# A change to a kernel

A Trainium2 kernel in raw Bass. Each change is traced through the code before it is run; then its result is given, and at the end why.

## The inputs

From the reference program:

~~~python
D_MODEL = 2048
BATCH = 1
SEQ = 256
DEPTH = 2
DEC_BATCH = 8
DEC_SEQ = 8
PAST_LEN = 2048
PAGE_SIZE = 128
W_GLA = 3 * D_MODEL // 8
W_LRU = 3 * D_MODEL // 8
W_RET = D_MODEL - W_GLA - W_LRU
H_GLA = 4
DV_GLA = W_GLA // H_GLA
DK_GLA = DV_GLA // 2
GLA_RANK = 16
GLA_TAU = 16.0
H_LRU = 8
BLK_LRU = W_LRU // H_LRU
LRU_CONV = 4
LRU_C = 8.0
H_RET = 4
DK_RET = W_RET // H_RET
DV_RET = W_RET // H_RET
ROPE_BASE = 10000.0
D_FF = 5632
FFN_CONV = 3
CHUNK = 64
EPS = 1e-6
IN_SIZES = (H_GLA * DK_GLA, H_GLA * DK_GLA, W_GLA, GLA_RANK, W_GLA, W_LRU, W_LRU, W_RET, W_RET, W_RET, W_RET)
N_IN = sum(IN_SIZES)
kernel_name = "hymba_gla_rglru_retention_convffn_step"
~~~

The reference program's inputs, by name, type and shape:

~~~text
x_prompt: float32 [1, 256, 2048]
x_sample: float32 [8, 8, 2048]
state_gla: float32 [2, 8, 4, 96, 192]
state_ret: float32 [2, 8, 4, 128, 128]
state_lru: float32 [2, 8, 768]
state_lru_conv: float32 [2, 8, 3, 768]
state_ffn_conv: float32 [2, 8, 2, 11264]
c_prompt: float32 [1, 2048]
c_sample: float32 [8, 2048]
norm1_g: float32 [2, 2048]
norm2_g: float32 [2, 2048]
final_g: float32 [2048]
w_ada: float32 [2, 2048, 12288]
b_ada: float32 [2, 12288]
w_in: float32 [2, 2048, 5904]
gla_w_alpha: float32 [2, 16, 384]
gla_b_alpha: float32 [2, 384]
gla_norm_g: float32 [2, 768]
lru_conv_w: float32 [2, 4, 768]
lru_conv_b: float32 [2, 768]
lru_w_a: float32 [2, 8, 96, 96]
lru_b_a: float32 [2, 768]
lru_w_x: float32 [2, 8, 96, 96]
lru_b_x: float32 [2, 768]
lru_lambda: float32 [2, 768]
ret_norm_g: float32 [2, 512]
w_out: float32 [2, 2048, 2048]
ffn_w_up: float32 [2, 2048, 11264]
ffn_conv_w: float32 [2, 3, 11264]
ffn_conv_b: float32 [2, 11264]
ffn_w_down: float32 [2, 5632, 2048]
~~~

## The kernel

This version passes the check below. Parts that the changes do not touch are left out, as marked.

~~~python
import concourse.bass as bass
from concourse import mybir
from concourse.alu_op_type import AluOpType as ALU
from contextlib import ExitStack
import math
D = 2048
DEPTH = 2
SEQ = 256
NS, TS = 8, 8
T = SEQ + NS * TS
W3 = 768
WR = 512
# ... lines 13 to 18 left out
P = 128
KC = D // P
NB_FF = 2 * D_FF // P
EPS = 1e-6
QSCALE = DK ** -0.5
SP = slice(0, SEQ)
# ... lines 25 to 36 stand in the diff
G_OUT = 200
G_UP, G_DOWN = [], []
_g = G_OUT + 64
# ... lines 40 to 45 left out
C_N1, C_N2, C_BADA = 0, 16, 32
C_GN, C_CW, C_CB, C_BA, C_BX, C_LAM, C_RN, C_FG, C_AL = 128, 134, 158, 164, 170, 176, 182, 186, 202
C_FF = 256
SH1, SC1, GA1, SH2, SC2, GA2 = (16 * i for i in range(6))
LEVELS = (64, 32, 16, 8, 4, 2, 1, 0)
def gla_segments(h):
    if h % 2 == 0:
        return [(h // 2 * 3, 0, 128, 0), (h // 2 * 3 + 1, 0, 64, 128)]
# ... lines 54 to 60 stand in the diff
        lay += [f"kvs{h}_{i}" for i in range(4)]
    lay += ["hs"] + [f"bc{j}" for j in range(6)]
    lay += ["lcv", "lco0", "lco1"] + [f"gate{g}_{j}" for j in range(6) for g in range(2)] + ["lho0", "lho1"]
    lay += [f"rvt{t}" for t in range(3)]
# ... lines 65 to 70 stand in the diff
    for part, names in enumerate((pro, lay, epi)):
        for i, name in enumerate(names):
            b = i % 4
# ... lines 74 to 83 stand in the diff
        spot = [base]
        def at(name, shape, dt, offset):
            return nc.alloc_sbuf_tensor_at(name, shape, dt, offset=offset)
# ... lines 87 to 94 left out
        m_at = spot[0]
        MH = new("MH", [P, KC, T], f32r)
        ML = new("ML", [P, KC, T], f32r)
        RAW = new("RAW", [P, 4, 4, 256], f32)
# ... lines 99 to 103 left out
        PAR = new("PAR", [P, 608], f32)
        MOD = new("MOD", [P, 96, 9], f32)
        CACT = new("CACT", [P, KC, 9], f32)
# ... lines 107 to 118 left out
        SEL = CST[0:64, 296:304]
        BLK = T * 4
        STG = at("STG", [P, 7, 128], f32, z_at)
# ... lines 122 to 127 stand in the diff
        DE = at("DE", [DK, H, T], f32, m_at + 14336)
        QP = at("QP", [DK, 2, T], f32, m_at + 19456)
        KP = at("KP", [DK, 2, T], f32, m_at + 22016)
        LA2 = at("LA2", [DK, H, T], f32, m_at + 19456)
# ... lines 132 to 170 left out
        OUTF = at("OUTF", [18, 2, 512], f32, z_at + 12 * BLK)
        YO = at("YO", [P, 3, D], f32, m_at)
        PS = ctx.enter_context(nc.psum_tensor("PS", [P, 8, 512], f32))
        def sem(name):
# ... lines 175 to 180 stand in the diff
        pair_free = [sem("pair_free0"), sem("pair_free1")]
        job_done = sem("job_done")
        bank_free = [sem(f"bank_free{i}") for i in range(4)]
# ... lines 184 to 264 left out
        def bank(name):
            return PS[:, 4 + JOB[name][2], :]
        def freed(name):
# ... lines 268 to 282 stand in the diff
            Q_DOWN.append(q + 2 * n)
            q += 2 * n + 8
        assert q == PANELS
# ... lines 286 to 288 left out
        w_ada, w_in, w_out = rows2(I["w_ada"]), rows2(I["w_in"]), rows2(I["w_out"])
        w_up, w_down = rows2(I["ffn_w_up"]), rows2(I["ffn_w_down"])
        @block.sync
        def _(sp):
            def load(s, src, width=256):
                sp.dma_start(RAW[:, s, :, 0:width], src).then_inc(raw_loaded[s], 16)
            def unit(l, m, s, src, width=256):
                sp.wait_ge(split_ready, l * GRANULES + 2 * m + 2)
                load(s, src, width)
            def block_of(w, row, col, width=256):
                return w[bass.ds(row, 512), bass.ds(col, width)].rearrange("(c p) n -> p c n", p=P)
            with sp.Fori(0, DEPTH) as l:
# ... lines 301 to 312 stand in the diff
                        unit(l, i * 4 + u, u, block_of(w_in, l * D + 512 * u, i * 192, 192), 192)
                n0 = 16
                for col, width in ((768, 256), (1024, 256), (1280, 256), (1552, 256), (1536, RANK)):
                    for u in range(4):
                        unit(l, n0 + u, u, block_of(w_in, l * D + 512 * u, col, width), width)
                    n0 += 4
                with sp.Fori(0, 16) as i:
# ... lines 320 to 326 stand in the diff
                first = 0
                for n, k in zip(PARTS, DOWN_K):
                    with sp.Fori(0, n) as i:
# ... lines 330 to 343 left out
        def _(pool):
# ... lines 345 to 354 left out
            with pool.Fori(0, DEPTH) as l:
# ... lines 356 to 409 left out
                pool.dma_start(SLC[:], I["state_lru_conv"].rearrange("l b k w -> (l b k) w")[bass.ds(l * 24, 24), :]).then_inc(lru_in, 16)
                pool.dma_start(SLH[:], I["state_lru"].rearrange("l b w -> (l b) w")[bass.ds(l * 8, 8), :]).then_inc(lru_in, 16)
                hold(lru_rows, l * 2 + 1)
                pool.dma_start(O["lconv_p"].rearrange("l b k w -> (l b k) w")[bass.ds(l * 3, 3), :], OLC[0:3, :]).then_inc(lru_out, 16)
                pool.dma_start(O["lconv_s"].rearrange("l b k w -> (l b k) w")[bass.ds(l * 24, 24), :], OLC[3:27, :]).then_inc(lru_out, 16)
                hold(lru_rows, l * 2 + 2)
                pool.dma_start(O["lru_p"].rearrange("l b w -> (l b) w")[bass.ds(l, 1), :], OLH[0:1, :]).then_inc(lru_out, 16)
                pool.dma_start(O["lru_s"].rearrange("l b w -> (l b) w")[bass.ds(l * 8, 8), :], OLH[1:9, :]).then_inc(lru_out, 16)
# ... lines 418 to 445 left out
        def _(act):
            A = nc.scalar.activation
            def drain():
                nc.scalar.drain()
            def signal(s, n=1):
                nc.scalar.drain().then_inc(s, n)
            def his(l, rounds, first, n=8):
                for g in range(first, first + n):
                    s, half, value = loaded(l, rounds, g)
                    if half == 0:
# ... lines 456 to 462 stand in the diff
                    src = src.rearrange("p (a b) -> p a b", a=out.shape[1])
                return A(out, src, func, **kw)
            def squares(l, n, src, ready, value):
                act.wait_ge(ready, value)
# ... lines 467 to 470 left out
            def hn_his(l, n):
                with act.Fori(0, KC // 2) as i:
                    act.wait_ge(hn_f32, l * 32 + 16 * n + i * 2 + 2)
                    for j in range(2):
                        A(HH[:, bass.ds(i * 2 + j, 1)], TMP[:, j:j + 1], ACT.Copy).then_inc(hn_hi, 1)
            act.wait_ge(job_done, job_value("c", 0))
            A(CACT[:], bank("c")[:, 0:144].rearrange("p (k s) -> p k s", k=KC), ACT.Silu).then_inc(freed("c"), 1)
# ... lines 478 to 483 stand in the diff
                    for j in range(2):
                        his(l, i * 2 + j, LOOK)
                        act.wait_ge(split_used, panel_used(l, i * 16 + 8 * j + 8))
                        A(Z[0:DK, bass.ds(i * 4 + 2 * j, 2), :], PS[0:DK, 2 * j:2 * j + 2, 0:T], ACT.Copy).then_inc(pair_free[j], 1)
                for j in range(4):
                    his(l, 0, G_V + 8 * j + LOOK)
                    act.wait_ge(split_used, panel_used(l, G_V + 8 * j + 8))
                    pr = j % 2
                    A(Z[:, 8 + 2 * j:10 + 2 * j, :], PS[:, 2 * pr:2 * pr + 2, 0:T], ACT.Copy).then_inc(pair_free[pr], 1)
                his(l, 0, G_GLR + LOOK)
                take("glr", l, TMP[0:RANK, 0, :], (0, T), slice(0, RANK)).then_inc(freed("glr"), 1)
                signal(glr_ready)
                with act.Fori(0, 8) as i:
                    for j in range(2):
                        his(l, i * 2 + j, G_REST + LOOK)
                        act.wait_ge(split_used, panel_used(l, i * 16 + G_REST + 8 * j + 8))
                        A(Z[:, bass.ds(i * 4 + (16 + 2 * j), 2), :], PS[:, 2 * j:2 * j + 2, 0:T], ACT.Copy).then_inc(pair_free[j], 1)
# ... lines 501 to 510 left out
                for t, (_, n) in enumerate(tiles):
                    take(f"vt{t}_0", l, VTM[0:n, t, 0:512], (0, 512), slice(0, n)).then_inc(freed(f"vt{t}_0"), 1)
                    take(f"vt{t}_1", l, VTM[0:n, t, 512:768], (0, 256), slice(0, n)).then_inc(freed(f"vt{t}_1"), 1)
                signal(v_ready)
                for h in range(H):
                    for k in range(7):
                        n = T if LEVELS[k] <= 4 else SEQ
                        act.wait_ge(diff_ready, l * 32 + (8 * h + k + 1))
# ... lines 519 to 524 stand in the diff
                    A(EB[:, h % 2, 0:2], BC[:, h, 127:256:128], ACT.Exp)
                    A(EB[:, h % 2, 2:10], BC[:, h, 263:320:8], ACT.Exp)
                    signal(decay_ready)
                    take(f"kt{h}", l, KTM[:, 0:2, :], (0, 192))
                    take(f"kt{h}", l, KTM[0:64, 2, :], (192, 288), slice(0, 64)).then_inc(freed(f"kt{h}"), 1)
                    signal(ktm_ready)
                    take(f"kv{h}_0", l, ST[:, 8, :], (0, DV), slice(0, DK)).then_inc(freed(f"kv{h}_0"), 1)
                    signal(s1_ready)
                    for i, (tile, r0, n, _) in enumerate(gla_segments(h)):
                        take(f"o{h}_{i}", l, Z[r0:r0 + n, 8 + tile, :], (0, T), slice(r0, r0 + n)).then_inc(freed(f"o{h}_{i}"), 1)
# ... lines 535 to 542 stand in the diff
                A(XE[:, :, 3:259], Z[:, 20:26, SP], ACT.Copy)
                A(XE[:, :, 259:347].rearrange("p j (b k) -> p j b k", k=11)[:, :, :, 3:11],
                  Z[:, 20:26, SS].rearrange("p j (b k) -> p j b k", k=TS), ACT.Copy)
                signal(xe_ready)
# ... lines 547 to 551 left out
                take("lco0", l, OLC[:, 0:512], (0, 512), slice(0, 27)).then_inc(freed("lco0"), 1)
                take("lco1", l, OLC[:, 512:768], (0, 256), slice(0, 27)).then_inc(freed("lco1"), 1)
                signal(lru_rows)
                for j in range(6):
                    for g, (dst, c) in enumerate(((GR, C_BA), (GI, C_BX))):
                        take(f"gate{g}_{j}", l, dst[:, j, :], (0, T), func=ACT.Sigmoid,
                             bias=PAR[:, c + j:c + j + 1]).then_inc(freed(f"gate{g}_{j}"), 1)
# ... lines 559 to 566 left out
                take("lho0", l, OLH[:, 0:512], (0, 512), slice(0, 9)).then_inc(freed("lho0"), 1)
                take("lho1", l, OLH[:, 512:768], (0, 256), slice(0, 9)).then_inc(freed("lho1"), 1)
# ... lines 569 to 571 left out
                A(MH[:, 6:12, :], GR[:], ACT.Copy).then_inc(mix_hi, 1)
# ... lines 573 to 579 left out
                for t, (_, n) in enumerate(tiles):
                    take(f"rvt{t}", l, RVT[0:n, t, :], (0, 512), slice(0, n)).then_inc(freed(f"rvt{t}"), 1)
                signal(v_ready)
                act.wait_ge(rtab_in, l * 80 + 80)
                for h in range(H):
                    take(f"rkt{h}", l, RKT[:, 0:2, :], (0, 256), scale=KD[:, 0, h:h + 1])
                    take(f"rkt{h}", l, RKT[0:64, 2, :], (256, 384), slice(0, 64),
                         scale=KD[0:64, 1, h:h + 1]).then_inc(freed(f"rkt{h}"), 1)
                    signal(ktm_ready)
                    take(f"rkv{h}_0", l, RST[:, 8, :], (0, DR)).then_inc(freed(f"rkv{h}_0"), 1)
                    signal(s1_ready)
                    take(f"ro{h}", l, Z[:, 40 + h, :], (0, T)).then_inc(freed(f"ro{h}"), 1)
# ... lines 592 to 601 stand in the diff
                hn_his(l, 1)
                first = 0
                for p, (n, k) in enumerate(zip(PARTS, DOWN_K)):
                    with act.Fori(0, n) as i:
                        for side in range(2):
                            his(l, i * 2 + side, G_UP[p] + LOOK)
                            if side:
                                act.wait_ge(conv_done, l * 44 + i * 2 + (2 * first + 3))
                                A(YC[:, 0:2, 0:336], YC[:, 0:2, 0:336], ACT.Silu).then_inc(silu_done, 1)
                            act.wait_ge(split_used, panel_used(l, i * 16 + (G_UP[p] + 8 * side + 8)))
                            act.wait_ge(conv_done, l * 44 + i * 2 + (2 * first + side + 1))
                            A(EXT[:, 2 * side:2 * side + 2, 2:258], PS[:, 2 * side:2 * side + 2, SP], ACT.Copy)
                            A(EXT[:, 2 * side:2 * side + 2, 258:338].rearrange("p j (b k) -> p j b k", k=10)[:, :, :, 2:10],
                              PS[:, 2 * side:2 * side + 2, SS].rearrange("p j (b k) -> p j b k", k=TS), ACT.Copy).then_inc(pair_free[side], 1)
                            signal(ext_ready)
                        act.wait_ge(hid_f32, l * 22 + i + (first + 1))
                        A(MH[:, bass.ds(i * 2, 2), :], HF[:], ACT.Copy).then_inc(hid_hi, 1)
# ... lines 619 to 621 left out
                    else:
                        job = 0
                        for q in range(8):
                            his(l, 0, G_DOWN[p] + 6 * q + LOOK, 6 if q < 7 else 2)
                            for _ in range(3 if q < 6 else 2):
                                if job >= 2:
                                    act.wait_ge(rows_out[job % 2], l * 352 + 32 * (job // 2))
                                take(f"xo{job}", l, OUTF[:, job % 2, :], (0, 512), slice(0, 18)).then_inc(freed(f"xo{job}"), 1)
# ... lines 630 to 639 left out
            for t, (_, n) in enumerate(tiles):
                for k in range(4):
                    take(f"y{t}_{k}", 0, YO[0:n, t, 512 * k:512 * k + 512], (0, 512), slice(0, n)).then_inc(freed(f"y{t}_{k}"), 1)
                signal(y_rows)
        @block.vector
        def _(dve):
            V = nc.vector
            HHf, MHf = HH[:].bitcast(f32), MH[:].bitcast(f32)
            def drain():
                V.drain()
            def signal(s, n=1):
                V.drain().then_inc(s, n)
            def los(l, rounds, first, n=8):
                for g in range(first, first + n):
                    s, half, _ = loaded(l, rounds, g)
                    dve.wait_ge(hi_ready, l * GRANULES + rounds * 8 + (g + 1))
                    V.tensor_tensor(WLO[:, g % 4], RAW[:, s, half:half + 2, :], WHI[:, g % 4].bitcast(f32),
                                    ALU.subtract).then_inc(split_ready, 1)
            def job_wait(name, l):
                dve.wait_ge(job_done, job_value(name, l))
            def rms(l, n, name, count):
                job_wait(name, l)
                V.tensor_scalar(RS[:], bank(name)[:, 0:T], 1.0 / D, EPS, ALU.mult, ALU.add).then_inc(freed(name), 1)
# ... lines 663 to 666 left out
            def apply_norm(l, n, sc, sh):
                with dve.Fori(0, KC // 2) as i:
# ... lines 669 to 679 left out
                    V.tensor_tensor(tmp, tmp, b.unsqueeze(3).broadcast_to([P, 2, NS, TS]), ALU.add)
                    signal(hn_f32, 2)
                    for j in range(2):
                        dve.wait_ge(hn_hi, l * 32 + 16 * n + i * 2 + (j + 1))
# ... lines 684 to 689 stand in the diff
                drain()
                dve.wait_ge(split_used, value)
                for j in range(2):
                    x = X[:, bass.ds(i * 2 + j, 1), SP]
# ... lines 694 to 697 left out
                V.drain().then_inc(pair_free[pr], 1)
# ... lines 699 to 704 left out
            for t, (tok, n) in enumerate(tiles):
                for k in range(4):
                    job_wait(f"x{t}_{k}", 0)
                    V.tensor_copy(X[:, 4 * k:4 * k + 4, tok],
                                  bank(f"x{t}_{k}").rearrange("p (j t) -> p j t", j=4)[:, :, 0:n]).then_inc(freed(f"x{t}_{k}"), 1)
            signal(x_new)
            dve.wait_ge(consts_in, 32)
            with dve.Fori(0, DEPTH) as l:
                drain()
                for i, (c, n, np_) in enumerate(((0, 128, P), (128, 74, P), (256, 88, P), (344, 88, P), (432, 88, P),
                                                (520, 88, P), (C_AL, 4, DK))):
                    job_wait(f"par{i}", l)
# ... lines 717 to 732 stand in the diff
                with dve.Fori(0, 4) as i:
                    los(l, i, LOOK)
                for j in range(4):
# ... lines 736 to 739 left out
                for h in range(H):
                    job_wait(f"alpha{h}", l)
                    V.tensor_scalar(DE[:, h, :], bank(f"alpha{h}")[0:DK, 0:T], PAR[0:DK, C_AL + h:C_AL + h + 1], None,
                                    ALU.add).then_inc(freed(f"alpha{h}"), 1)
# ... lines 744 to 754 left out
                for h in range(H):
                    s = h % 2
                    V.memset(ATT[:, s, :], 0.0)
                    def diff(k):
                        hs, n = LEVELS[k], T if LEVELS[k] <= 4 else SEQ
# ... lines 760 to 763 left out
                    def pick(k):
                        n = 320 if LEVELS[k] <= 4 else SEQ
                        job_wait(f"lev{h}_{k}", l)
# ... lines 767 to 773 left out
                        op.then_inc(freed(f"lev{h}_{k}"), 1)
# ... lines 775 to 798 left out
                    V.tensor_tensor(KTMM[:], KTM[0:64, 2:3, :].broadcast_to([64, NS, DK]),
                                    SEL.unsqueeze(2).broadcast_to([64, NS, DK]), ALU.mult).then_inc(ktmm_ready, 1)
                    dve.wait_ge(state_in, l * 128 + 16 * (h + 1))
                    job_wait(f"kv{h}_1", l)
                    V.scalar_tensor_tensor(ST[:, 9, :], ST[:, 8, :], EB[:, s, 1:2], bank(f"kv{h}_1")[0:DK, 0:DV],
                                           ALU.mult, ALU.add).then_inc(freed(f"kv{h}_1"), 1)
                    for i in range(4):
                        job_wait(f"kvs{h}_{i}", l)
# ... lines 807 to 810 left out
                        op.then_inc(freed(f"kvs{h}_{i}"), 1)
                    signal(state_new)
                def head_norm(n, name, bcs, width, c, z0, gate, count):
                    job_wait(name, l)
                    V.tensor_scalar(TMP[0:H, 1, :], bank(name)[0:H, 0:T], 1.0 / width, EPS, ALU.mult, ALU.add).then_inc(freed(name), 1)
# ... lines 816 to 833 left out
                V.tensor_copy(H0[:], bank("lcv")[:, 144:192].rearrange("p (j b) -> p j b", j=6)).then_inc(freed("lcv"), 1)
# ... lines 835 to 861 left out
                V.tensor_tensor(GR[:], GR[:], C8[:, 2, :].unsqueeze(2).broadcast_to([P, 6, T]), ALU.mult).then_inc(la_ready, 1)
# ... lines 863 to 867 left out
                V.scalar_tensor_tensor(GR[:], AA[:], 1.0, GR[:], ALU.add, ALU.mult).then_inc(em_ready, 1)
# ... lines 869 to 896 left out
                for h in range(H):
                    s = h % 2
                    V.tensor_tensor(RQE[:, s, :], Z[:, 32 + h, :], QD[:, h, :], ALU.mult)
                    job_wait(f"rqk{h}", l)
# ... lines 901 to 903 left out
                    V.tensor_tensor(RAT[0:64, s, SS], b[0:64, SS], RD[0:64, h, 128:192], ALU.mult).then_inc(freed(f"rqk{h}"), 1)
                    signal(att_ready)
                    dve.wait_ge(ktm_ready, l * 8 + (h + 5))
                    V.tensor_tensor(RKM[:], RKT[0:64, 2:3, :].broadcast_to([64, NS, DR]),
                                    SEL.unsqueeze(2).broadcast_to([64, NS, DR]), ALU.mult).then_inc(ktmm_ready, 1)
                    dve.wait_ge(state_in, l * 128 + 16 * (h + 5))
                    g = math.exp(128 * math.log1p(-2.0 ** (-5 - h))), math.exp(TS * math.log1p(-2.0 ** (-5 - h)))
                    job_wait(f"rkv{h}_1", l)
                    V.scalar_tensor_tensor(RST[:, 9, :], RST[:, 8, :], g[0], bank(f"rkv{h}_1")[:, 0:DR],
                                           ALU.mult, ALU.add).then_inc(freed(f"rkv{h}_1"), 1)
                    for i in range(2):
                        job_wait(f"rkvs{h}_{i}", l)
                        st = RST[:, 4 * i:4 * i + 4, :]
                        V.scalar_tensor_tensor(st, st, g[1], bank(f"rkvs{h}_{i}").rearrange("p (a b) -> p a b", a=4),
                                               ALU.mult, ALU.add).then_inc(freed(f"rkvs{h}_{i}"), 1)
                    signal(state_new)
                dve.wait_ge(gates_ready, l * 3 + 3)
# ... lines 921 to 926 stand in the diff
                    for _ in range(3 if q < 6 else 2):
                        job_wait(f"hist{job}", l)
                        V.tensor_copy(HIST[:, 4 * job:4 * job + 4, :],
                                      bank(f"hist{job}")[:, 0:64].rearrange("p (a b) -> p a b", a=4)).then_inc(freed(f"hist{job}"), 1)
# ... lines 931 to 936 left out
                first = 0
                for p, (n, k) in enumerate(zip(PARTS, DOWN_K)):
                    with dve.Fori(0, n) as i:
                        for side in range(2):
# ... lines 941 to 947 left out
                            dve.wait_ge(ext_ready, l * 44 + i * 2 + (2 * first + side + 1))
# ... lines 949 to 959 left out
                        dve.wait_ge(silu_done, l * 22 + i + (first + 1))
# ... lines 961 to 964 left out
                        dve.wait_ge(hid_hi, l * 22 + i + (first + 1))
                        V.tensor_tensor(ML[:, bass.ds(i * 2, 2), :], HF[:], MHf[:, bass.ds(i * 2, 2), :], ALU.subtract).then_inc(hid_ready, 1)
# ... lines 967 to 976 left out
            job_wait("ssf", 0)
            V.tensor_scalar(RS[:], bank("ssf")[:, 0:T], 1.0 / D, EPS, ALU.mult, ALU.add).then_inc(freed("ssf"), 1)
# ... lines 979 to 982 left out
            for k in range(KC):
                V.scalar_tensor_tensor(SQ[:, k, :], X[:, k, :], PAR[:, C_FG + k:C_FG + k + 1], RS[:], ALU.mult, ALU.mult).then_inc(hn_f32, 1)
        @block.tensor
        def _(pe):
            def mm(out, w, x, start, stop):
                return nc.tensor.matmul(out, w, x, start=start, stop=stop)
            def more(out, w, x):
                return nc.tensor.matmul(out, w, x, start=False, stop=True, skip_group_check=True)
            def begin(name, l):
                pe.wait_ge(freed(name), bank_value(name, l))
                return bank(name)
            def granules(l, rounds, first, k0, pr, act_h, act_l, widths, last, n, ready=None, out=None):
                for g in range(n):
# ... lines 996 to 998 left out
                    pe.wait_ge(split_ready, l * GRANULES + rounds * 8 + (first + g + 9))
# ... lines 1000 to 1014 left out
            def panel(l, rounds, first, pr, free, act_h, act_l, widths=FULL, n=8, ready=None):
                pe.wait_ge(pair_free[pr], free)
                granules(l, rounds, first, 0, pr, act_h, act_l, widths, 2 * n - 1, n, ready)
            def ones_sum(name, l, value):
                b = begin(name, l)
                for k in range(KC):
                    if k % 4 == 0:
# ... lines 1022 to 1027 stand in the diff
                for out, src in pieces:
                    op = nc.tensor.transpose(out, src, IDENT[0:src.shape[0], 0:src.shape[0]])
                op.then_inc(job_done, 1)
# ... lines 1031 to 1038 left out
            pe.wait_ge(c_ready, 1)
            with pe.Fori(0, DEPTH) as l:
                pe.wait_ge(params_in, l * 272 + 272)
# ... lines 1042 to 1057 stand in the diff
                    for j in range(2):
                        panel(l, i * 2 + j, 0, j, pair_value(l, Q_QK // 2 + i), HH, HL, ((0, DK), (DK, DK)), ready=hn1)
                for j in range(4):
                    panel(l, 0, G_V + 8 * j, j % 2, pair_value(l, (Q_V + j) // 2), HH, HL)
                begin("glr", l)
                granules(l, 0, G_GLR, 0, 0, HH, HL, ((0, 128),), KC - 1, 8, out=bank("glr"))
                with pe.Fori(0, 8) as i:
                    for j in range(2):
# ... lines 1066 to 1081 stand in the diff
                            q, kk = QP[:, k % 2, :], KP[:, k % 2, :]
                        else:
                            q, kk = Z[0:DK, h, :], Z[0:DK, 4 + h, :]
# ... lines 1085 to 1093 stand in the diff
                    pe.wait_ge(ktm_ready, l * 8 + (h + 1))
                    b = begin(f"kv{h}_0", l)
                    mm(b[0:DK, 0:DV], KTM[:, 0, :], VTM[:, 0, v0:v0 + DV], True, True).then_inc(job_done, 1)
                    pe.wait_ge(att_ready, l * 8 + (h + 1))
# ... lines 1098 to 1103 stand in the diff
                        mm(b[:, 128:256], VTM[:, 1, v], ATT[:, s, 128:256], True, False)
                        mm(b[:, 128:256], ST[:, 8, c:c + m], QP[:, 1, 128:256], False, True)
                        mm(b[:, 256:320], VTM[0:64, 2, v], ATT[0:64, s, 256:320], True, True)
                        for e in range(NS):
# ... lines 1108 to 1121 stand in the diff
                    op = mm(b[0:H, 0:T], HIND[:, j, :], Z[:, j, :], j == 0, j == 5)
# ... lines 1123 to 1146 stand in the diff
                        for i, (k, c, r, w) in enumerate(parts):
                            args = b[r:r + w, 0:T], GW[g][:, q + k, c:c + w], XC[:, q + k, :]
                            op = more(*args) if i else mm(*args, True, True)
# ... lines 1150 to 1175 stand in the diff
                    b = begin(f"ro{h}", l)
                    mm(b[:, 0:128], RVT[:, 0, v], RAT[:, s, 0:128], True, True)
                    mm(b[:, 128:256], RVT[:, 1, v], RAT[:, s, 128:256], True, False)
                    mm(b[:, 128:256], RST[:, 8, :], RQE[:, s, 128:256], False, True)
                    mm(b[:, 256:320], RVT[0:64, 2, v], RAT[0:64, s, 256:320], True, True)
                    for e in range(NS):
# ... lines 1182 to 1195 stand in the diff
                    op = mm(b[0:H, 0:T], RIND[:, j, :], Z[:, 36 + j, :], j == 0, j == 3)
# ... lines 1197 to 1204 stand in the diff
                    panel(l, 0, G_OUT + 8 * q, q % 2, pair_value(l, (Q_OUT + q) // 2), MH, ML)
                    if q == 0:
                        pe.wait_ge(hist_in, l * 16 + 16)
# ... lines 1208 to 1215 left out
                first = 0
                for p, (n, k) in enumerate(zip(PARTS, DOWN_K)):
# ... lines 1218 to 1222 left out
                    def hidden(k):
                        pe.wait_ge(hid_ready, l * 22 + (first - n + k // 2))
# ... lines 1225 to 1237 left out
            pe.wait_ge(hn_f32, DEPTH * 32 + KC)
# ... lines 1239 to 1246 left out
PAST = 2048
# ... lines 1248 to 1251 left out
def constants():
# ... lines 1253 to 1266 left out
    for k, hs in enumerate(LEVELS):
# ... lines 1268 to 1276 left out
    pos = np.concatenate([np.arange(SEQ), PAST + np.tile(np.arange(TS), NS)]).astype(np.float32)
# ... lines 1278 to 1296 left out
def kernel(**inputs):
# ... lines 1298 to 1303 left out
    I = {n: nc.dram_tensor(f"in_{n}", a.shape, mybir.dt.from_np(a.dtype), kind="ExternalInput").ap() for n, a in arrays.items()}
# ... lines 1305 to 1308 left out
~~~

## The check

Each version is built for the chip and then run in the instruction-level simulator with its race detector on. The run must end, and the outputs must be finite and agree with the reference within bounds. A version can fail by a data race, a semaphore race, a deadlock, NaN or inf, wrong values, a read of memory that it has not written, or a refusal by the build. The simulator fills memory that was never written with NaN and refuses most reads of bytes that still belong to an earlier tile.

## Change 1, to the kernel above

~~~diff
--- before.py
+++ after.py
@@ -25,12 +25,15 @@
 SS = slice(SEQ, T)
 ADA_PANELS = 6 * D // 256
 ADA_UNITS = 4 * ADA_PANELS
+ADA_FIRST = ADA_PANELS // 3
+ADA_LATE = 4 * (ADA_PANELS - ADA_FIRST)
 W_IN_UNITS = 4 * 25
 PARTS = (8, 8, 6)
 DOWN_K = (4, 4, 3)
 MAIN_UNITS = W_IN_UNITS + 32 + sum(8 * n for n in PARTS) + sum(8 * k for k in DOWN_K)
 UNITS = ADA_UNITS + MAIN_UNITS
 GRANULES = 2 * MAIN_UNITS
+LATE_AT = W_IN_UNITS + 2
 PANELS = ADA_PANELS + 24 + 8 + 2 * sum(PARTS) + 24
 LOOK = 4
 G_QK, G_V, G_GLR, G_REST = 0, 32, 64, 72
@@ -54,7 +57,7 @@
     return [(h // 2 * 3 + 1, 64, 64, 0), (h // 2 * 3 + 2, 0, 128, 64)]
 def psum_jobs():
     pro = ["c"] + [f"x{t}_{k}" for t in range(3) for k in range(4)]
-    lay = [f"par{i}" for i in range(7)] + ["ss1", "glr"]
+    lay = [f"par{i}" for i in range(7)] + ["ss1", "mod0", "glr"]
     lay += [f"alpha{h}" for h in range(H)] + [f"vt{t}_{k}" for t in range(3) for k in range(2)]
     for h in range(H):
         lay += [f"lev{h}_{i}" for i in range(8)] + [f"kt{h}", f"kv{h}_0", f"o{h}_0", f"o{h}_1", f"kv{h}_1"]
@@ -65,6 +68,7 @@
     for h in range(H):
         lay += [f"rqk{h}", f"rkt{h}", f"rkv{h}_0", f"ro{h}", f"rkv{h}_1", f"rkvs{h}_0", f"rkvs{h}_1"]
     lay += ["rhs"] + [f"rbc{j}" for j in range(4)]
+    lay += ["mod1", "mod2"]
     lay += [f"hist{j}" for j in range(22)] + ["ss2"] + [f"xo{j}" for j in range(22)]
     epi = ["ssf"] + [f"y{t}_{k}" for t in range(3) for k in range(4)]
     table, per_bank = {}, [[0] * 4, [0] * 4, [0] * 4]
@@ -74,10 +78,15 @@
             table[name] = (part, i, b, per_bank[part][b])
             per_bank[part][b] += 1
     return table, [len(pro), len(lay)], per_bank
+def late_units(names):
+    first = list(names).index("alpha0") + 1
+    return {name: v for v, name in enumerate(list(names)[first:first + ADA_LATE])}
 def build(nc, I, O):
     f32, f32r, u8 = mybir.dt.float32, mybir.dt.float32r, mybir.dt.uint8
     ACT = mybir.ActivationFunctionType
     JOB, NJOB, NBANK = psum_jobs()
+    LATE = late_units(JOB)
+    assert JOB["mod1"][1] > JOB[list(LATE)[-1]][1]
     ctx = ExitStack()
     with ctx:
         base = (nc.sbuf_base + 31) // 32 * 32
@@ -122,6 +131,8 @@
         XIN = at("XIN", [P, 3, D], f32, z_at + 8 * BLK)
         CIN = at("CIN", [9, D], f32, z_at + 28 * BLK)
         SQ = at("SQ", [P, KC, T], f32, z_at + 16 * BLK)
+        ROWS = at("ROWS", [9, ADA_LATE // 4 * 256], f32, m_at - 2 * KC * BLK)
+        assert ADA_LATE // 4 * 256 * 4 <= 2 * KC * BLK
         VTM = at("VTM", [P, 3, W3], f32, m_at)
         MSK = at("MSK", [P, 8, 192], f32, m_at)
         BC = at("BC", [DK, H, T], f32, m_at + 9216)
@@ -175,6 +186,7 @@
             return ctx.enter_context(nc.semaphore(name))
         raw_loaded = [sem(f"raw_loaded{i}") for i in range(4)]
         ada_used = sem("ada_used")
+        rows_mod = sem("rows_mod")
         hi_ready = sem("hi_ready")
         split_ready = sem("split_ready")
         split_used = sem("split_used")
@@ -268,15 +280,17 @@
             return bank_free[JOB[name][2]]
         def loaded(l, rounds, g):
             u = g // 2
-            return u % 4, g % 2 * 2, (l * (UNITS // 4) + rounds + ((ADA_UNITS + u) // 4 + 1)) * 16
+            pos = 4 * ADA_FIRST + u + (ADA_LATE if u >= LATE_AT else 0)
+            return u % 4, g % 2 * 2, (l * (UNITS // 4) + rounds + (pos // 4 + 1)) * 16
         def panel_used(l, g_end):
             return l * GRANULES + g_end + LOOK
         def pair_value(l, k):
             return l * (PANELS // 2) + k + 1
-        Q_QK = ADA_PANELS
+        Q_QK = ADA_FIRST
         Q_V = Q_QK + 4
         Q_REST = Q_V + 4
-        Q_OUT = Q_REST + 16
+        Q_LATE = Q_REST + 16
+        Q_OUT = Q_LATE + ADA_LATE // 4
         Q_UP, Q_DOWN, q = [], [], Q_OUT + 8
         for n in PARTS:
             Q_UP.append(q)
@@ -301,12 +315,12 @@
                 for u in range(4):
                     sp.wait_ge(split_ready, l * GRANULES + 2 * u + 2)
                     load(u, block_of(w_ada, l * D + 512 * u, 0))
-                with sp.Fori(1, ADA_PANELS) as i:
+                with sp.Fori(1, ADA_FIRST) as i:
                     for u in range(4):
                         sp.wait_ge(ada_used, l * ADA_UNITS + i * 4 + (u - 3))
                         load(u, block_of(w_ada, l * D + 512 * u, i * 256))
                 for u in range(4):
-                    sp.wait_ge(ada_used, l * ADA_UNITS + (ADA_UNITS - 3 + u))
+                    sp.wait_ge(ada_used, l * ADA_UNITS + (4 * ADA_FIRST - 3 + u))
                     load(u, block_of(w_in, l * D + 512 * u, 0, 192), 192)
                 with sp.Fori(1, 4) as i:
                     for u in range(4):
@@ -320,7 +334,21 @@
                     for u in range(4):
                         unit(l, i * 4 + n0 + u, u, block_of(w_in, l * D + 512 * u, i * 256 + 1808))
                 n0 += 64
-                with sp.Fori(0, 8) as i:
+                for u in range(2):
+                    unit(l, n0 + u, u, block_of(w_out, l * D + 512 * u, 0))
+                for u in range(4):
+                    sp.wait_ge(split_ready, l * GRANULES + 2 * (LATE_AT + u) + 2)
+                    load((2 + u) % 4, block_of(w_ada, l * D + 512 * u, 256 * ADA_FIRST))
+                with sp.Fori(1, ADA_LATE // 4) as i:
+                    for u in range(4):
+                        sp.wait_ge(ada_used, l * ADA_UNITS + i * 4 + (4 * ADA_FIRST - 3 + u))
+                        load((2 + u) % 4, block_of(w_ada, l * D + 512 * u, i * 256 + 256 * ADA_FIRST))
+                for u in range(2, 6):
+                    sp.wait_ge(ada_used, l * ADA_UNITS + (ADA_UNITS - 5 + u))
+                    load(u % 4, block_of(w_out, l * D + 512 * (u % 4), u // 4 * 256))
+                for u in range(6, 8):
+                    unit(l, n0 + u, u % 4, block_of(w_out, l * D + 512 * (u % 4), 256))
+                with sp.Fori(2, 8) as i:
                     for u in range(4):
                         unit(l, i * 4 + n0 + u, u, block_of(w_out, l * D + 512 * u, i * 256))
                 n0 += 32
@@ -456,7 +484,15 @@
                         act.wait_ge(raw_loaded[s], value)
                     act.wait_ge(split_used, l * GRANULES + rounds * 8 + (g + 1))
                     A(WHI[:, g % 4], RAW[:, s, half:half + 2, :], ACT.Copy).then_inc(hi_ready, 1)
+            late = [0]
+            def late_rows(l, name):
+                while 4 * late[0] + 3 <= LATE.get(name, -1 if late[0] == 0 else ADA_LATE - 1 if JOB[name][1] > JOB["rqk3"][1] else -1):
+                    q = late[0]
+                    act.wait_ge(ada_used, l * ADA_UNITS + 4 * (ADA_FIRST + q + 1))
+                    A(ROWS[:, 256 * q:256 * q + 256], PS[0:9, q % 2 * 2, 0:256], ACT.Copy).then_inc(pair_free[q % 2], 1)
+                    late[0] += 1
             def take(name, l, out, cols, rows=slice(0, P), func=ACT.Copy, **kw):
+                late_rows(l, name)
                 act.wait_ge(job_done, job_value(name, l))
                 src = bank(name)[rows, cols[0]:cols[1]]
                 if len(out.shape) == 3:
@@ -478,6 +514,11 @@
             signal(c_ready)
             with act.Fori(0, DEPTH) as l:
                 squares(l, 0, X, x_new, l * 24 + 1)
+                with act.Fori(0, ADA_FIRST // 2) as i:
+                    for j in range(2):
+                        act.wait_ge(ada_used, l * ADA_UNITS + i * 8 + (4 * j + 4))
+                        A(ROWS[:, bass.ds(i * 512 + 256 * j, 256)], PS[0:9, 2 * j, 0:256], ACT.Copy).then_inc(pair_free[j], 1)
+                signal(rows_mod)
                 his(l, 0, 0, LOOK)
                 hn_his(l, 0)
                 with act.Fori(0, 2) as i:
@@ -519,6 +560,8 @@
                         A(DE[:, k % 2, 0:n], DE[:, k % 2, 0:n], ACT.Abs)
                         drain()
                         A(DE[:, k % 2, 0:n], DE[:, k % 2, 0:n], ACT.Exp, scale=-1.0).then_inc(decay_ready, 1)
+                        if k:
+                            late_rows(l, f"lev{h}_{k - 1}")
                     act.wait_ge(diff_ready, l * 32 + (8 * h + 8))
                     A(DE[:, 2, :], DE[:, 2, :], ACT.Exp)
                     A(DE[:, 3, :], BC[:, h, :], ACT.Exp)
@@ -535,8 +578,10 @@
                 drain()
                 A(Z[:, 0:6, :], Z[:, 8:14, :], ACT.Square).then_inc(osq_ready, 1)
                 A(Z[:, 14:20, :], Z[:, 14:20, :], ACT.Silu).then_inc(gates_ready, 1)
+                late_rows(l, "hs")
                 act.wait_ge(hms_ready, l * 2 + 1)
                 A(TMP[0:H, 1, :], TMP[0:H, 1, :], ACT.Sqrt).then_inc(hrms_ready, 1)
+                late_rows(l, "bc5")
                 act.wait_ge(mix_f32, l * 3 + 1)
                 A(MH[:, 0:6, :], Z[:, 8:14, :], ACT.Copy).then_inc(mix_hi, 1)
                 drain()
@@ -592,10 +637,14 @@
                 drain()
                 A(Z[:, 36:40, :], Z[:, 40:44, :], ACT.Square).then_inc(osq_ready, 1)
                 A(Z[:, 44:48, :], Z[:, 44:48, :], ACT.Silu).then_inc(gates_ready, 1)
+                late_rows(l, "rhs")
                 act.wait_ge(hms_ready, l * 2 + 2)
                 A(TMP[0:H, 1, :], TMP[0:H, 1, :], ACT.Sqrt).then_inc(hrms_ready, 1)
+                late_rows(l, "rbc3")
                 act.wait_ge(mix_f32, l * 3 + 3)
                 A(MH[:, 12:16, :], Z[:, 40:44, :], ACT.Copy).then_inc(mix_hi, 1)
+                late_rows(l, list(LATE)[-1])
+                signal(rows_mod)
                 for q in range(8):
                     his(l, 0, G_OUT + 8 * q + LOOK)
                 squares(l, 1, X, x_mid, l * 8 + 8)
@@ -684,6 +733,15 @@
                         V.tensor_tensor(HL[:, bass.ds(i * 2 + j, 1)], TMP[:, j:j + 1], HHf[:, bass.ds(i * 2 + j, 1)],
                                         ALU.subtract).then_inc(hn_ready, 1)
                 drain()
+            def modulation(l, name, first):
+                job_wait(name, l)
+                V.tensor_tensor(MOD[:, first:first + 32, :], bank(name)[:, 0:288].rearrange("p (m s) -> p m s", s=9),
+                                PAR[:, C_BADA + first:C_BADA + first + 32].unsqueeze(2).broadcast_to([P, 32, 9]),
+                                ALU.add).then_inc(freed(name), 1)
+                drain()
+            def scale_by(sc, c):
+                V.scalar_tensor_tensor(MOD[:, sc:sc + 16, :], MOD[:, sc:sc + 16, :], 1.0,
+                                       PAR[:, c:c + 16].unsqueeze(2).broadcast_to([P, 16, 9]), ALU.add, ALU.mult)
             def add_back(l, gate, i, pr, done, value):
                 drain()
                 V.tensor_copy(GS[:], MOD[:, bass.ds(i * 2 + gate, 2), :])
@@ -717,16 +775,8 @@
                     V.tensor_copy(PAR[0:np_, c:c + n], bank(f"par{i}")[0:np_, 0:n]).then_inc(freed(f"par{i}"), 1)
                 signal(par_ready)
                 rms(l, 0, "ss1", 0)
-                with dve.Fori(0, ADA_PANELS // 2) as i:
-                    for j in range(2):
-                        dve.wait_ge(ada_used, l * ADA_UNITS + i * 8 + (4 * j + 4))
-                        V.tensor_tensor(MOD[:, bass.ds(i * 4 + 2 * j, 2), :], PS[:, 2 * j:2 * j + 2, 0:9],
-                                        PAR[:, bass.ds(i * 4 + (C_BADA + 2 * j), 2)].unsqueeze(2).broadcast_to([P, 2, 9]),
-                                        ALU.add).then_inc(pair_free[j], 1)
-                drain()
-                for sc, c in ((SC1, C_N1), (SC2, C_N2)):
-                    V.scalar_tensor_tensor(MOD[:, sc:sc + 16, :], MOD[:, sc:sc + 16, :], 1.0,
-                                           PAR[:, c:c + 16].unsqueeze(2).broadcast_to([P, 16, 9]), ALU.add, ALU.mult)
+                modulation(l, "mod0", 0)
+                scale_by(SC1, C_N1)
                 los(l, 0, 0, LOOK)
                 drain()
                 apply_norm(l, 0, SC1, SH1)
@@ -921,6 +971,9 @@
                 head_norm(1, "rhs", "rbc", DR, C_RN, 40, 44, 4)
                 dve.wait_ge(mix_hi, l * 3 + 3)
                 V.tensor_tensor(ML[:, 12:16, :], Z[:, 40:44, :], MHf[:, 12:16, :], ALU.subtract).then_inc(mix_ready, 1)
+                modulation(l, "mod1", 32)
+                modulation(l, "mod2", 64)
+                scale_by(SC2, C_N2)
                 job = 0
                 for q in range(8):
                     los(l, 0, G_OUT + 8 * q + LOOK)
@@ -1022,6 +1075,25 @@
                         pe.wait_ge(sq_ready, value + k // 4 + 1)
                     op = mm(b[:, 0:T], ONES, SQ[:, k, :], k == 0, k == KC - 1)
                 op.then_inc(job_done, 1)
+            def ada_unit(u, s, value, pr):
+                pe.wait_ge(raw_loaded[s], value)
+                for c in range(4):
+                    op = mm(PS[0:9, 2 * pr, 0:256], CACT[:, 4 * u + c, :], RAW[:, s, c, :],
+                            4 * u + c == 0, 4 * u + c == KC - 1)
+                op.then_inc(ada_used, 1)
+            def ahead(name, l):
+                if name in LATE:
+                    v = LATE[name]
+                    q, u = v // 4, v % 4
+                    if u == 0:
+                        pe.wait_ge(pair_free[q % 2], pair_value(l, (Q_LATE + q) // 2))
+                    pos = 4 * ADA_FIRST + LATE_AT + v
+                    ada_unit(u, pos % 4, (l * (UNITS // 4) + (pos // 4 + 1)) * 16, q % 2)
+            def mod_turn(l, k):
+                pe.wait_ge(rows_mod, l * 2 + k + 1)
+                for i in range(k + 1):
+                    turn(f"mod{k + i}", l, [(bank(f"mod{k + i}")[:, 9 * m:9 * m + 9],
+                                             ROWS[:, 4096 * i + 128 * m:4096 * i + 128 * m + 128]) for m in range(32)])
             def turn(name, l, pieces):
                 begin(name, l)
                 pe.sem_inc(turns, 1)
@@ -1042,16 +1114,12 @@
                 for i, (r, c) in enumerate(((128, 128), (74, 128), (88, 128), (88, 128), (88, 128), (88, 128), (4, DK))):
                     turn(f"par{i}", l, [(bank(f"par{i}")[0:c, 0:r], STG[0:r, i, 0:c])])
                 ones_sum("ss1", l, l * 8)
-                with pe.Fori(0, ADA_PANELS // 2) as i:
+                with pe.Fori(0, ADA_FIRST // 2) as i:
                     for j in range(2):
                         pe.wait_ge(pair_free[j], pair_value(l, i))
                         for u in range(4):
-                            pe.wait_ge(raw_loaded[u], (l * (UNITS // 4) + i * 2 + (j + 1)) * 16)
-                            for c in range(4):
-                                for m in range(2):
-                                    op = mm(PS[:, 2 * j + m, 0:9], RAW[:, u, c, 128 * m:128 * m + 128],
-                                            CACT[:, 4 * u + c, :], 4 * u + c == 0, 4 * u + c == KC - 1)
-                            op.then_inc(ada_used, 1)
+                            ada_unit(u, u, (l * (UNITS // 4) + i * 2 + (j + 1)) * 16, j)
+                mod_turn(l, 0)
                 def hn1(k):
                     pe.wait_ge(hn_ready, l * 32 + k)
                 with pe.Fori(0, 2) as i:
@@ -1066,16 +1134,19 @@
                         panel(l, i * 2 + j, G_REST, j, pair_value(l, Q_REST // 2 + i), HH, HL)
                 pe.wait_ge(glr_ready, l + 1)
                 for h in range(H):
+                    ahead(f"alpha{h}", l)
                     b = begin(f"alpha{h}", l)
                     mm(b[0:DK, 0:T], WAL[:, DK * h:DK * h + DK], TMP[0:RANK, 0, :], True, True).then_inc(job_done, 1)
                 pe.wait_ge(z_ready, l + 1)
                 for t, (tok, n) in enumerate(tiles):
                     for k in range(2):
+                        ahead(f"vt{t}_{k}", l)
                         b = bank(f"vt{t}_{k}")
                         turn(f"vt{t}_{k}", l, [(b[0:n, 128 * j:128 * j + 128], Z[:, 8 + 4 * k + j, tok]) for j in range(4 - 2 * k)])
                 for h in range(H):
                     s = h % 2
                     for k in range(8):
+                        ahead(f"lev{h}_{k}", l)
                         b = begin(f"lev{h}_{k}", l)
                         if k < 7:
                             pe.wait_ge(qk_ready, l * 64 + (16 * h + 2 * k + 2))
@@ -1085,9 +1156,11 @@
                         for tok, n in (tiles if LEVELS[k] <= 4 else tiles[0:2]):
                             op = mm(b[0:n, tok], kk[:, tok], q[:, tok], True, True)
                         op.then_inc(job_done, 1)
+                    ahead(f"kt{h}", l)
                     pe.wait_ge(qk_ready, l * 64 + (16 * h + 16))
                     b = bank(f"kt{h}")
                     turn(f"kt{h}", l, [(b[0:n, DK * t:DK * t + DK], KP[:, 1, tok]) for t, (tok, n) in enumerate(tiles)])
+                    ahead(f"kv{h}_0", l)
                     if h == 0:
                         pe.wait_ge(v_ready, l * 2 + 1)
                     v0 = DV * h
@@ -1098,6 +1171,7 @@
                     pe.wait_ge(s1_ready, l * 8 + (h + 1))
                     pe.wait_ge(state_in, l * 128 + 16 * (h + 1))
                     for i, (_, r0, m, c) in enumerate(gla_segments(h)):
+                        ahead(f"o{h}_{i}", l)
                         b = begin(f"o{h}_{i}", l)[r0:r0 + m]
                         v = slice(v0 + c, v0 + c + m)
                         mm(b[:, 0:128], VTM[:, 0, v], ATT[:, s, 0:128], True, True)
@@ -1108,14 +1182,17 @@
                             tok = slice(SEQ + TS * e, SEQ + TS * e + TS)
                             op = more(b[:, tok], ST[:, e, c:c + m], QP[:, 1, tok])
                         op.then_inc(job_done, 1)
+                    ahead(f"kv{h}_1", l)
                     b = begin(f"kv{h}_1", l)
                     mm(b[0:DK, 0:DV], KTM[:, 1, :], VTM[:, 1, v0:v0 + DV], True, True).then_inc(job_done, 1)
                     pe.wait_ge(ktmm_ready, l * 8 + (h + 1))
                     for i in range(4):
+                        ahead(f"kvs{h}_{i}", l)
                         b = begin(f"kvs{h}_{i}", l)
                         for j in range(2):
                             op = mm(b[0:DK, DV * j:DV * j + DV], KTMM[:, 2 * i + j, :], VTM[0:64, 2, v0:v0 + DV], True, True)
                         op.then_inc(job_done, 1)
+                ahead("hs", l)
                 b = begin("hs", l)
                 pe.wait_ge(osq_ready, l * 2 + 1)
                 for j in range(6):
@@ -1123,24 +1200,28 @@
                 op.then_inc(job_done, 1)
                 pe.wait_ge(hrs_ready, l * 2 + 1)
                 for j in range(6):
+                    ahead(f"bc{j}", l)
                     b = begin(f"bc{j}", l)
                     h = j // 3 * 2
                     halves = ((h, 0, 64), (h + 1, 64, 64)) if j % 3 == 1 else ((h + j % 3 // 2, 0, 128),)
                     for hh, r, w in halves:
                         op = mm(b[r:r + w, 0:T], IDENT[0:H, hh:hh + 1].broadcast_to([H, w]), TMP[0:H, 0, :], True, True)
                     op.then_inc(job_done, 1)
+                ahead("lcv", l)
                 pe.wait_ge(lru_in, l * 224 + 224)
                 b = bank("lcv")
                 turn("lcv", l, [(b[:, 24 * j:24 * j + 24], SLC[:, 128 * j:128 * j + 128]) for j in range(6)]
                      + [(b[:, 144 + 8 * j:152 + 8 * j], SLH[:, 128 * j:128 * j + 128]) for j in range(6)])
                 pe.wait_ge(lco_ready, l + 1)
                 for k in range(2):
+                    ahead(f"lco{k}", l)
                     b = bank(f"lco{k}")
                     turn(f"lco{k}", l, [(b[0:27, 128 * j:128 * j + 128], LCO[:, 4 * k + j, :]) for j in range(4 - 2 * k)])
                 pe.wait_ge(xc_ready, l + 1)
                 for j in range(6):
                     q, m = j // 3 * 3, j % 3
                     for g in range(2):
+                        ahead(f"gate{g}_{j}", l)
                         b = begin(f"gate{g}_{j}", l)
                         parts = (((0, 0, 0, 128), (1, 0, 96, 32)), ((1, 32, 0, 128), (0, 128, 0, 64), (2, 0, 64, 64)),
                                  ((2, 64, 0, 128), (1, 160, 0, 32)))[m]
@@ -1150,26 +1231,32 @@
                         op.then_inc(job_done, 1)
                 pe.wait_ge(lho_ready, l + 1)
                 for k in range(2):
+                    ahead(f"lho{k}", l)
                     b = bank(f"lho{k}")
                     turn(f"lho{k}", l, [(b[0:9, 128 * j:128 * j + 128], LHO[:, 4 * k + j, :]) for j in range(4 - 2 * k)])
                 for t, (tok, n) in enumerate(tiles):
+                    ahead(f"rvt{t}", l)
                     b = bank(f"rvt{t}")
                     turn(f"rvt{t}", l, [(b[0:n, 128 * j:128 * j + 128], Z[:, 40 + j, tok]) for j in range(4)])
                 pe.wait_ge(rope_done, l * 2 + 2)
                 for h in range(H):
                     s = h % 2
                     q, k, v = Z[:, 32 + h, :], Z[:, 36 + h, :], slice(DR * h, DR * h + DR)
+                    ahead(f"rqk{h}", l)
                     b = begin(f"rqk{h}", l)
                     for tok, n in tiles:
                         op = mm(b[0:n, tok], k[:, tok], q[:, tok], True, True)
                     op.then_inc(job_done, 1)
+                    ahead(f"rkt{h}", l)
                     b = bank(f"rkt{h}")
                     turn(f"rkt{h}", l, [(b[0:n, DR * t:DR * t + DR], k[:, tok]) for t, (tok, n) in enumerate(tiles)])
+                    ahead(f"rkv{h}_0", l)
                     if h == 0:
                         pe.wait_ge(v_ready, l * 2 + 2)
                     pe.wait_ge(ktm_ready, l * 8 + (h + 5))
                     b = begin(f"rkv{h}_0", l)
                     mm(b[:, 0:DR], RKT[:, 0, :], RVT[:, 0, v], True, True).then_inc(job_done, 1)
+                    ahead(f"ro{h}", l)
                     pe.wait_ge(att_ready, l * 8 + (h + 5))
                     pe.wait_ge(s1_ready, l * 8 + (h + 5))
                     pe.wait_ge(state_in, l * 128 + 16 * (h + 5))
@@ -1182,14 +1269,17 @@
                         tok = slice(SEQ + TS * e, SEQ + TS * e + TS)
                         op = more(b[:, tok], RST[:, e, :], RQE[:, s, tok])
                     op.then_inc(job_done, 1)
+                    ahead(f"rkv{h}_1", l)
                     b = begin(f"rkv{h}_1", l)
                     mm(b[:, 0:DR], RKT[:, 1, :], RVT[:, 1, v], True, True).then_inc(job_done, 1)
                     pe.wait_ge(ktmm_ready, l * 8 + (h + 5))
                     for i in range(2):
+                        ahead(f"rkvs{h}_{i}", l)
                         b = begin(f"rkvs{h}_{i}", l)
                         for j in range(4):
                             op = mm(b[:, DR * j:DR * j + DR], RKM[:, 4 * i + j, :], RVT[0:64, 2, v], True, True)
                         op.then_inc(job_done, 1)
+                ahead("rhs", l)
                 b = begin("rhs", l)
                 pe.wait_ge(osq_ready, l * 2 + 2)
                 for j in range(4):
@@ -1197,8 +1287,10 @@
                 op.then_inc(job_done, 1)
                 pe.wait_ge(hrs_ready, l * 2 + 2)
                 for j in range(4):
+                    ahead(f"rbc{j}", l)
                     b = begin(f"rbc{j}", l)
                     mm(b[:, 0:T], IDENT[0:H, j:j + 1].broadcast_to([H, 128]), TMP[0:H, 0, :], True, True).then_inc(job_done, 1)
+                mod_turn(l, 1)
                 pe.wait_ge(mix_ready, l * 3 + 3)
                 job = 0
                 for q in range(8):
~~~

### Trace

**Step 1, hunks.**
- Constants: ADA_PANELS = 48, ADA_UNITS = 192, ADA_FIRST = 16, ADA_LATE = 128, MAIN_UNITS = 100+32+176+88 = 396, UNITS = 588, LATE_AT = 102.
- `psum_jobs`: adds mod0, mod1, mod2.
- `late_units`: maps 128 job names after alpha0.
- `ROWS`: [9, 8192] f32 at `m_at - 2 * KC * BLK`. `rows_mod`: new semaphore.
- `loaded`, Q values: new positions for RAW slots and pair counts.
- SP: ada loads split into 16 early and 32 late panels, the late ones between w_out units 101 and 102.
- ACT: copies PS banks 0 and 2 into ROWS and frees the pairs.
- DVE: `modulation` and `scale_by` replace the direct reads of pair banks.
- PE: `ada_unit` with CACT stationary, `ahead` before jobs, `mod_turn` transposes.

**Step 2, RAW slots and counts.** Does every consumer name the slot and count that SP loads? For w_in, pos = 64+u. Late unit v has pos = 166+v, slot (2+v)%4, matching `load((2 + u) % 4, ...)`. w_out unit 102 has pos 102+64+128 = 294, slot 2, and 102%4 = 2. All counts are (pos//4+1)·16 plus l·147·16, and 588/4 = 147.
Can a loop with `rounds` straddle LATE_AT, since the test sees only the constant g? REST has g 76..83, u 38..41, rounds to 15, hence units to 101. `G_OUT + LOOK` = 204 starts exactly at unit 102. The cut is exact.

**Step 3, RAW overwrite.** `split_ready` carries an offset of 8 (PE waits `first + g + 9` for granule g). Late unit 0 waits 2·102+2 = 206, which is 198 granules, so unit 99−1 = 98, the previous tenant of slot 2, is split. Later panels: i=1, u=0 waits 64+4−3 = 65, the completion of late unit 0. Last, i=31, u=3: 64+124−3+3 = 188, unit index 187, same slot. w_out u=2 waits 192−5+2 = 189, index 188, slot 2; u=5 waits 192, index 191, slot 1. Units 106 and 107 go back to `unit`, needing 102 and 103 split. Nothing is overwritten early. Early w_in loads wait 64−3+u, also the right tenant.

**Step 4, pair counts.** Q_QK = 16, Q_V = 20, Q_REST = 24, Q_LATE = 40, Q_OUT = 72; then 8+44+24 gives 148 = PANELS. Late q=0 waits 21 on pair 0: frees in the layer are 8+2+2+8 = 20 plus the initial one that `pair_value` presumes. Banks 0 and 2 stay apart from job banks 4..7, and PE's write of panel q+2 waits for ACT's read of q. The accumulation group of a panel stays open over other jobs, but they write other banks, and the Trainium skill's PSUM page confines a first matmul's clearing to its own bank and quadrants.

**Step 5, operands.** Out [9,256] has stationary CACT[:, k, :] [128,9] and moving RAW [128,256]: both fp32, K = 128, 1 KiB of one bank. Transpose: ROWS [9,128] with IDENT 9×9 to [128,9] at columns 9m, 288 in all. `modulation` reads one PSUM and one SBUF input. Legal. The product transposes what the old code made, and the turn restores [128 rows, 9].

**Step 6, pacing: can PE and ACT block each other?** Job order from alpha1: alpha1..3 = 0..2, vt = 3..8, heads at 9, 26, 43, 60 (17 each), hs 77, bc 78..83, lcv 84, lco 85..86, gates 87..98, lho 99..100, rvt 101..103, retention at 104, 111, 118, 125; the last is rkv3_0 = 127. PE's start of panel q+2 (v = 4q+8) needs ACT's copy of q.
- q=0 is copied at vt0_0, q=1 at vt2_0; panels 2 and 3 start at 8 and 12. Open.
- q=2 (last unit 11) at k=3 of head 0; panel 4 starts at 16, lev0_7. q=3 at kt0; panel 5 starts at 20. q=4 at o0_0; panel 6 starts at 24.
- q=5 (unit 23) at head 1, k=1; panel 7 starts at 28, lev1_2.
- q=9 and q=10 at head 2, k=1; panel 11 starts at 44, lev2_1.
- q=13 (unit 55, kv2_1) comes only at head 3, k=1, since o2_1 is 54; panel 15 starts at 60 = lev3_0. So PE stands before lev3_0 until ACT has passed `diff_ready` for k=1.

**Step 7, that tight place.** Would DVE need job lev3_0 before diff(1)? `pick` waits for the job and `diff` is a separate helper; DE has two slots (`DE[:, k % 2, ...]`), but the call order is in left-out lines. If pick(0) preceded diff(1), a hang would follow; the printed lines show none. ACT itself gives decay 1 before calling `late_rows`, so it withholds nothing older. Left open, as a risk.

**Step 8, the rest of the pacing.** q=18 (75) is copied at `late_rows(l, "hs")` before the `hms_ready` wait; panel 20 starts at bc2. At "bc5" q=19 and 20 are copied, unit 83 being issued before bc5, and panel 21 starts at lcv. q=21 at gate0_0, 22 at gate0_2, 23 at 95, 24 at lho0, 25 at rvt2, 26 at ro0, 27 at rkt1. q=28 and 29 at rkt2 (119); panel 30 starts at 120. q=30 at rkt3, q=31 at rkv3_0. All precede their dependents. In the epilogue 4·32+3 = 131 exceeds 127, so no stray copy is traced, and for glr the default is −1.

**Step 9, ROWS memory.** 32768 bytes start 40960 below `m_at`; HH and HL are 20480 each, which fits their sizes, though their allocation is left out. Early: ACT overwrites after `ada_used` of this layer, and PE completes matmuls in order, so the previous layer's HH reads are over. DVE reaches `apply_norm`, whose `hn_f32` releases ACT's HH writes, only after the mod0 job. Late: copies follow units issued after the G_REST panels. mod1 reads columns 0..4095, mod2 4096..8191, before norm 2 refills HH. Whether another mid-layer buffer sits there is in lines 132 to 170, unseen.

**Step 10, signals and values.** `rows_mod` gets two increments a layer, each on a drain; waits are l·2+1 and l·2+2. mod0 fills MOD 0..31 (SH1, SC1); mod1 32..63 (GA1, SH2); mod2 64..95 (SC2, GA2), before `add_back` of the out panels. `modulation` ends in a drain before `scale_by`, and PAR holds C_BADA and C_N2 from this layer. Job order mod0 after ss1 and before glr, and mod1, mod2 after rbc3, agrees with PE.

**Step 11, weighing.** No fault is met on the printed lines. The riskiest access is ACT's late write of ROWS over the HH area, closed by `act.wait_ge(ada_used, ...)` behind PE's in-order matmuls. Remaining doubts are an unseen alias of that area and the DVE order at lev3_0. The forecast is a pass.

Verdict before the run: it passes the check (chance of passing: 77 in 100).

### Result

The version passed the check.

## Why change 1 passed

A near version failed with a data race:

~~~text
PsumBankConflict: PSUM bank conflict (core 0): Activation READ(PS) and the earlier PE WRITE(PS) both use PSUM bank 0, partitions 0-31, and nothing orders them: the earlier instruction is PE instruction #2854 and engine Activation is only synchronized with PE instructions through #2853.
Prior Instruction I-9629 :  PE Matmult wait:S[raw_loaded1]>=R[PE_tmp_9605] out=[dt.float32@PS_set:[[4096, 9], [1, 256]]] in=[dt.float32@RAW_54_set+1024:[[4096, 128], [1, 256]], dt.float32@CACT_61_set+108:[[144, 128], [1, 9]]] start_tensor_calc=False stop_tensor_calc=False tile_size=(128, 32) tile_position=(0, 0) 
[cut]
~~~

From that version to this one:

~~~diff
--- before.py
+++ after.py
@@ -487,7 +487,5 @@
             late = [0]
             def late_rows(l, name):
-                if name not in LATE:
-                    return
-                while 4 * late[0] + 3 <= LATE[name]:
+                while 4 * late[0] + 3 <= LATE.get(name, -1 if late[0] == 0 else ADA_LATE - 1 if JOB[name][1] > JOB["rqk3"][1] else -1):
                     q = late[0]
                     act.wait_ge(ada_used, l * ADA_UNITS + 4 * (ADA_FIRST + q + 1))
@@ -581,6 +579,8 @@
                 A(Z[:, 0:6, :], Z[:, 8:14, :], ACT.Square).then_inc(osq_ready, 1)
                 A(Z[:, 14:20, :], Z[:, 14:20, :], ACT.Silu).then_inc(gates_ready, 1)
+                late_rows(l, "hs")
                 act.wait_ge(hms_ready, l * 2 + 1)
                 A(TMP[0:H, 1, :], TMP[0:H, 1, :], ACT.Sqrt).then_inc(hrms_ready, 1)
+                late_rows(l, "bc5")
                 act.wait_ge(mix_f32, l * 3 + 1)
                 A(MH[:, 0:6, :], Z[:, 8:14, :], ACT.Copy).then_inc(mix_hi, 1)
@@ -638,6 +638,8 @@
                 A(Z[:, 36:40, :], Z[:, 40:44, :], ACT.Square).then_inc(osq_ready, 1)
                 A(Z[:, 44:48, :], Z[:, 44:48, :], ACT.Silu).then_inc(gates_ready, 1)
+                late_rows(l, "rhs")
                 act.wait_ge(hms_ready, l * 2 + 2)
                 A(TMP[0:H, 1, :], TMP[0:H, 1, :], ACT.Sqrt).then_inc(hrms_ready, 1)
+                late_rows(l, "rbc3")
                 act.wait_ge(mix_f32, l * 3 + 3)
                 A(MH[:, 12:16, :], Z[:, 40:44, :], ACT.Copy).then_inc(mix_hi, 1)
@@ -1170,5 +1172,4 @@
                     pe.wait_ge(state_in, l * 128 + 16 * (h + 1))
                     for i, (_, r0, m, c) in enumerate(gla_segments(h)):
-                        ahead(f"o{h}_{i}", l)
                         ahead(f"o{h}_{i}", l)
                         b = begin(f"o{h}_{i}", l)[r0:r0 + m]
~~~

The most breakable place is the count on `ada_used`. ACT copies panel q after `act.wait_ge(ada_used, l * ADA_UNITS + 4 * (ADA_FIRST + q + 1))`, which means "panel q complete" only if each name in `LATE` issues its unit exactly once. The single `ahead(f"o{h}_{i}", l)` in the loop keeps that true, and `ada_unit` increments once, on its last matmul. This rule comes from the code.

The near version repeats that call. For o0_0, v = 19: panel 4, u = 3, bank 0, slot (166+19)%4 = 1. The first copy raises the count to 64+20 = 84, exactly what ACT's late_rows awaits at o0_0. The repeat then writes bank 0 again with nothing between it and ACT's read.

The message fits: the write waits on `raw_loaded1`; RAW+1024 elements is slot 1, c = 0; CACT+108 elements is k = 12, so u = 3, c = 0. ACT is synchronized through #2853, and #2854 is the repeat's first matmul. No other repeated name has u = 3 on an even panel, so o0_0 is near certain.

With one call, PE's next write to bank 0 is panel 6, held by `pair_free` until ACT's copy. The Trainium skill's PSUM page counts a TensorE write against another engine's read of one bank and quadrant as a collision.

On a chip. No chip run of this version is shown, and a pass in the simulator leaves that open.

The trace in hindsight. The forecast was right, and steps 4 and 6 decided it: ACT's read of panel q is ordered against panel q+2, and each copy precedes its dependent start. Recounted, job positions 0 to 127, panel 4's copy at o0_0 and the bank alternation hold. The trace never counted the `ahead` calls per `LATE` name, which is where the near version broke; steps 6 to 8 took one call each for granted. Step 7 rested on left-out DVE order and step 9 on the left-out lines 132 to 170; the pass closes both doubts for this build in the simulator. The offset of 8 in step 3 was inferred from the waits.

To carry over. When units of work are threaded through many existing call sites and a semaphore counts them, check that each scheduled name has exactly one issuing call, because a repeated one rewrites its bank after the count that admits the reader.
